# A change to a kernel

A Trainium2 kernel in raw Bass. Each change is traced through the code before it is run; then its result is given, and at the end why.

## The inputs

From the reference program:

~~~python
D_MODEL = 2048
BATCH = 1
SEQ = 256
DEPTH = 1
N_HEADS_MLA = 8
Q_LORA = 512
KV_LORA = 256
MLA_NOPE = 128
MLA_ROPE = 64
MLA_V = 128
MLA_QK = MLA_NOPE + MLA_ROPE
DIL_GROUPS = ((128, 1), (512, 4), (2048, 16))
N_DIL_GROUPS = len(DIL_GROUPS)
N_HEADS_DIL = 8
DIL_HEAD = 128
DIL_ROT = DIL_HEAD // 4
ROPE_THETA = 500000.0
D_FF = 5632
PLE_DIM = 256
EPS = 1e-6
Q_BLOCK = 128
NEG = -1e30
OFF_CQ = 0
OFF_CKV = OFF_CQ + Q_LORA
OFF_KR = OFF_CKV + KV_LORA
OFF_DIL = OFF_KR + MLA_ROPE
DIL_QKV = N_DIL_GROUPS * 3 * N_HEADS_DIL * DIL_HEAD
OFF_GATE = OFF_DIL + DIL_QKV
N_BRANCH = 2
D_IN = OFF_GATE + N_BRANCH * D_MODEL
kernel_name = "hybrid_mla_dilated_gated_macaron"
_drawn_inputs = setup_inputs
def setup_inputs(seed: int = 0) -> dict:
    key = jax.random.key(seed)
    ks = jax.random.split(key, 32)
    f32 = jnp.float32
    def nrm(k, shape, fan):
        return jax.random.normal(k, shape, f32) * fan ** -0.5
    def gain(k, shape):
        return 1.0 + 0.1 * jax.random.normal(k, shape, f32)
    Dp = DEPTH
    return {
        "x": jax.random.normal(ks[0], (BATCH, SEQ, D_MODEL), f32),
        "p": jax.random.normal(ks[1], (DEPTH, BATCH, SEQ, PLE_DIM), f32),
        "positions": jnp.arange(SEQ, dtype=jnp.int32)[None, :]
        + jax.random.randint(ks[2], (BATCH, 1), 0, 4096, dtype=jnp.int32),
        "g_ffn1": gain(ks[3], (Dp, D_MODEL)),
        "w1_gate": nrm(ks[4], (Dp, D_MODEL, D_FF), D_MODEL),
        "w1_up": nrm(ks[5], (Dp, D_MODEL, D_FF), D_MODEL),
        "w1_down": nrm(ks[6], (Dp, D_FF, D_MODEL), D_FF),
        "g_mix": gain(ks[7], (Dp, D_MODEL)),
        "w_in": nrm(ks[8], (Dp, D_MODEL, D_IN), D_MODEL),
        "g_cq": gain(ks[9], (Dp, Q_LORA)),
        "w_uq": nrm(ks[10], (Dp, Q_LORA, N_HEADS_MLA * MLA_QK), Q_LORA),
        "g_ckv": gain(ks[11], (Dp, KV_LORA)),
        "w_ukv": nrm(ks[12], (Dp, KV_LORA, N_HEADS_MLA * (MLA_NOPE + MLA_V)), KV_LORA),
        "g_q_mla": gain(ks[13], (Dp, MLA_QK)),
        "g_k_mla": gain(ks[14], (Dp, MLA_QK)),
        "g_q_dil": gain(ks[15], (Dp, N_DIL_GROUPS, DIL_HEAD)),
        "g_k_dil": gain(ks[16], (Dp, N_DIL_GROUPS, DIL_HEAD)),
        "w_br_mla": nrm(ks[17], (Dp, N_HEADS_MLA * MLA_V, D_MODEL), N_HEADS_MLA * MLA_V),
        "w_br_dil": nrm(ks[18], (Dp, N_HEADS_DIL * DIL_HEAD, D_MODEL), N_HEADS_DIL * DIL_HEAD),
        "w_o": nrm(ks[19], (Dp, D_MODEL, D_MODEL), D_MODEL),
        "g_ffn2": gain(ks[20], (Dp, D_MODEL)),
        "w2_gate": nrm(ks[21], (Dp, D_MODEL, D_FF), D_MODEL),
        "w2_up": nrm(ks[22], (Dp, D_MODEL, D_FF), D_MODEL),
        "w2_down": nrm(ks[23], (Dp, D_FF, D_MODEL), D_FF),
        "g_ple": gain(ks[24], (Dp, D_MODEL)),
        "w_ple_gate": nrm(ks[25], (Dp, D_MODEL, D_MODEL), D_MODEL),
        "w_ple_proj": nrm(ks[26], (Dp, PLE_DIM, D_MODEL), PLE_DIM),
    }
def setup_inputs(seed=0):
    import zlib
    import numpy as np
    out = dict(_drawn_inputs(seed))
    spreads = {}
    factors = {'g_cq': 6.361,
     'g_ckv': 4.235,
     'g_q_mla': 6.081,
     'g_k_mla': 6.695,
     'g_q_dil': 6.84,
     'g_k_dil': 7.211,
     'g_ple': 37.093,
     'g_ffn2': 3.411}
    for name, (base, spread) in spreads.items():
        noise = np.random.default_rng([zlib.crc32(name.encode()), seed]).standard_normal(out[name].shape)
        drawn = base * np.exp(spread * noise) if base else spread * noise
        out[name] = __import__('jax').numpy.asarray(drawn.astype(out[name].dtype))
    for name, factor in factors.items():
        out[name] = (out[name] * factor).astype(out[name].dtype)
    return out
~~~

## The kernel

This version passes the check below. Parts that the changes do not touch are left out, as marked.

~~~python
from contextlib import ExitStack
import concourse.bass as bass
from concourse import mybir
ALU = mybir.AluOpType
ACT = mybir.ActivationFunctionType
AX_X = mybir.AxisListType.X
F32 = mybir.dt.float32
F32R = mybir.dt.float32r
BF16 = mybir.dt.bfloat16
I32 = mybir.dt.int32
ds = bass.ds
P = 128
BANK = 512
SLOTS = 4
UNIT = 1024
EPS = 1e-6
PRIMED = 1
# ... lines 18 to 25 left out
        self.eng, self.sem, self.n, self.past = eng, sem, 0, 0
# ... lines 27 to 35 left out
def hybrid_layer(nc, out, x, p, positions, g_ffn1, w1_gate, w1_up, w1_down, g_mix, w_in, g_cq, w_uq,
# ... lines 37 to 39 left out
    _, S, D = x.shape
# ... lines 41 to 43 left out
    QK = g_q_mla.shape[1]
    GROUPS, HD = g_q_dil.shape[1:]
    NOPE = HD
    ROPE = QK - NOPE
    H = w_br_dil.shape[1] // HD
    ROT = HD // 4
    LAT = LQ + LKV + ROPE
    OFF_GATE = LAT + GROUPS * 3 * H * HD
    NF = inverse_frequencies.shape[1]
    T, KD, KF = S // P, D // P, FF // P
# ... lines 54 to 56 left out
    NG = LQ // P + LKV // P
    FFN_TURNS, FFN_BODY = FF // BANK, 2 * KD // 2
    MERGE_TURNS, MERGE_BODY = D // BANK, 2 * (KD // 2 + H // 2)
# ... lines 60 to 63 left out
    (U_GU1, U_DOWN1, U_LAT, U_V0, U_UQ, U_UKV, U_V1, U_QK, U_V2, U_MERGE, U_WO, U_GU2, U_DOWN2, U_PLE) = starts
    UNITS = sum(counts)
    DOWN_ORDER = (0, 1, 2, 11, 3, 4, 16, 5, 17, 6, 18, 7, 19, 8, 20, 9, 21, 10, 12, 13, 14, 15)
    DOWN_PAIRS = (11, 16, 17, 18, 19, 20, 21)
# ... lines 68 to 71 left out
    with ExitStack() as ctx:
        def sem(name):
            return ctx.enter_context(nc.semaphore(name))
        def sb(name, shape, dt=F32):
            return ctx.enter_context(nc.sbuf_tensor(name, shape, dt))
        ps = ctx.enter_context(nc.psum_tensor("ps", [P, 8, BANK], F32))
# ... lines 78 to 89 left out
        KB = 1024
# ... lines 91 to 93 left out
        def whole(name, where, shape, dt=F32):
            return nc.alloc_sbuf_tensor_at(name, shape, dt, offset=front + where)
        res = whole("res", 0, [P, T, D])
        hT = whole("hT", 16 * KB, [P, KD, 2, S], F32R)
        hTh, hTl = hT[:, :, 0, :], hT[:, :, 1, :]
# ... lines 99 to 101 left out
        def at(name, where, shape, dt=F32):
            size = 4
            for n in shape[1:]:
                size *= n
            assert where + size <= room, (name, where, size, room)
            return nc.alloc_sbuf_tensor_at(name, shape, dt, offset=base + where)
# ... lines 108 to 110 left out
        FH, FL = at("FH", 0, [P, 4, 3, P], F32R), at("FL", 6 * KB, [P, 4, 3, P], F32R)
        sums, ends = at("sums", 12 * KB, [P, 4, BANK]), at("ends", 20 * KB, [P, 4, BANK])
        TH, TL = at("TH", 28 * KB, [P, 4, BANK], F32R), at("TL", 36 * KB, [P, 4, BANK], F32R)
        whole_x, forms = at("whole_x", 28 * KB, [P, 3, 2, S]), at("forms", 36 * KB, [P, 4, 3, P])
# ... lines 115 to 117 left out
        for q in range(len(DOWN_PAIRS)):
            place, where = (at, 97 * KB) if q == 0 else (whole, 32 * KB + (q - 1) * 3 * KB) if q < 6 else (at, 92 * KB)
# ... lines 120 to 122 left out
        sg, gs = at("sg", 88 * KB, [P, T, BANK]), at("gs", 92 * KB, [P, T, BANK])
        junk = at("junk", 88 * KB, [P, UNIT])
        grow_1, grow_rest = at("grow_1", 16 * KB, [KD, P]), at("grow_rest", 17 * KB, [3 * KD + NG + 2, P])
        angle, turns, freq = (at(n, 96 * KB + 256 * j, [P, NF]) for j, n in enumerate(("angle", "turns", "freq")))
        pos_i, pos_f = at("pos_i", 96 * KB + 768, [P, T], I32), at("pos_f", 96 * KB + 800, [P, T])
        q_tok, kv_tok = at("q_tok", 0, [P, T, H * QK]), at("kv_tok", 16 * KB, [P, T, H * (NOPE + HD)])
        cTh, cTl = at("cTh", 32 * KB, [P, NG, S], F32R), at("cTl", 38 * KB, [P, NG, S], F32R)
        nT = at("nT", 32 * KB, [P, H, 2, S])
        rh = at("rh", 48 * KB, [P, T, 2, H, ROPE])
        rT = at("rT", 56 * KB, [P, 2, H // 2, S])
        sq = at("sq", 56 * KB, [P, H * QK])
        tmpA, tmpB = at("tmpA", 62 * KB, [P, H, ROPE // 2]), at("tmpB", 63 * KB, [P, H, ROPE // 2])
        k_rot = at("k_rot", 96 * KB, [P, T, ROPE])
        c_tok = at("c_tok", 88 * KB, [P, T, LAT])
        prob_m, pT_m = at("prob_m", 88 * KB, [P, 2, 2 * P]), at("pT_m", 90 * KB, [P, 2 * P])
        om = at("om", 0, [P, H, 2, S], F32R)
        omh, oml = om[:, :, 0, :], om[:, :, 1, :]
        qT, kT = at("qT", 16 * KB, [P, H, GROUPS, S]), at("kT", 40 * KB, [P, H, GROUPS, S])
        vd = at("vd", 64 * KB, [P, GROUPS, T * UNIT])
        tok = at("tok", 88 * KB, [P, T, UNIT])
        ropeA, ropeB = (at(n, 96 * KB + 512 * j, [P, H, ROT // 2]) for j, n in enumerate(("ropeA", "ropeB")))
        prob_d, pT_d = at("prob_d", 88 * KB, [P, 2, 6 * P]), at("pT_d", 94 * KB, [P, 6 * P])
        sg_first = at("sg_first", 97 * KB, [P, T, BANK])
        od = at("od", 16 * KB, [P, H, 2, S], F32R)
# ... lines 147 to 152 stand in the diff
        raw_in = [sem(f"raw_in{j}") for j in range(SLOTS)]
        hi_ready, lo_ready = sem("hi_ready"), sem("lo_ready")
        unit_done = sem("unit_done")
        x_first, x_in = sem("x_first"), [sem(f"x_in{j}") for j in range(4)]
        ident_in, row1_in, rows_in, consts_in, gains_in, p_in = (
            sem(n) for n in ("ident_in", "row1_in", "rows_in", "consts_in", "gains_in", "p_in"))
        ones_ready, gains_turned, gcol_ready, angles_ready, tables_ready = (
            sem(n) for n in ("ones_ready", "gains_turned", "gcol_ready", "angles_ready", "tables_ready"))
        ss_ready, var_ready, dev_ready, inv_ready = (sem(n) for n in ("ss_ready", "var_ready", "dev_ready", "inv_ready"))
        turned, tr_hi, tr_lo = sem("turned"), sem("tr_hi"), sem("tr_lo")
        sig_ready, am_ready, a_turned, a_raw, ah_ready, a_ready = (
            sem(n) for n in ("sig_ready", "am_ready", "a_turned", "a_raw", "ah_ready", "a_ready"))
        forms_raw, forms_hi, forms_ready, sums_ready, TH_ready, TL_ready, fast_done, p1_out, g1_free, ends_ready, ups_out, a_forms_raw, a_forms_hi, a_forms_ready, g1_out = (
            sem(n) for n in ("forms_raw", "forms_hi", "forms_ready", "sums_ready", "TH_ready", "TL_ready", "fast_done",
                             "p1_out", "g1_free", "ends_ready", "ups_out", "a_forms_raw", "a_forms_hi", "a_forms_ready", "g1_out"))
        res_ready = sem("res_ready")
        lat_tok, lat_ss, lat_var, lat_dev, lat_ready = (
            sem(n) for n in ("lat_tok", "lat_ss", "lat_var", "lat_dev", "lat_ready"))
        uq_tok, ukv_tok, uq_tok_1, ukv_tok_1 = (sem(n) for n in ("uq_tok", "ukv_tok", "uq_tok_1", "ukv_tok_1"))
        mla_sq, mla_var, mla_dev, mla_inv, mla_scaled, q_rotated, mla_ready, mla_turned, rT_q, rT_k, nT_even, nT_odd = (
            sem(n) for n in ("mla_sq", "mla_var", "mla_dev", "mla_inv", "mla_scaled", "q_rotated", "mla_ready",
                             "mla_turned", "rT_q", "rT_k", "nT_even", "nT_odd"))
        dil_tok, dil_sq, dil_ss, dil_var, dil_dev, dil_ready, dil_turned, dil_T, dil_v = (
            sem(n) for n in ("dil_tok", "dil_sq", "dil_ss", "dil_var", "dil_dev", "dil_ready", "dil_turned",
                             "dil_T", "dil_v"))
        score_done, masked, exp_done, prob_ready, prob_turned, pT_ready, pv_done, o_hi, o_lo = (
            sem(n) for n in ("score_done", "masked", "exp_done", "prob_ready", "prob_turned", "pT_ready",
# ... lines 180 to 185 stand in the diff
        dve_step = sem("dve_step")
        ssq = small[:, 0:4]
        var, dev, inv, nwt = (small[:, 4 + 2 * j:6 + 2 * j] for j in range(4))
        css, cvar, cdev, cinv, cnwt = (small[:, 12 + 4 * j:16 + 4 * j] for j in range(5))
        mss, mvar, mdev, minv, mnwt = (small[:, 32 + 32 * j:64 + 32 * j] for j in range(5))
        dss, dvar, ddev, dinv, dnwt = (small[:, 32 + 32 * j:48 + 32 * j] for j in range(5))
        s_max, s_bias, s_sum, s_inv = (small[:, 192 + 16 * j:208 + 16 * j] for j in range(4))
        kss_m = small[:, 10:12]
        FAST_TURNS, FAST_PAIRS = range(1, FFN_TURNS - 1), (1, 3, 5)
        def fast(n):
# ... lines 196 to 204 stand in the diff
            return K == KF and i < K and DOWN_ORDER[i // 2] in DOWN_PAIRS
        def fasts_down(r, half, i):
            return (r // 2) * FASTS + TURN_FASTS + half * len(DOWN_PAIRS) + DOWN_PAIRS.index(DOWN_ORDER[i // 2])
        def down_forms(r, c):
            return [(r // 2 * len(DOWN_PAIRS) + q, q, p) for q, p in enumerate(DOWN_PAIRS) if p // 2 == c]
        CHUNK_HIGHS = (4, 5, 6, 8, 9, 10, 12, 13)
        def left_blocks(K, k):
            if K == KF:
                return {39: (0,), 40: (1, 2), 41: (3,)}.get(k, ())
# ... lines 214 to 217 left out
        LAST = [(0, 0, BANK, 4), (0, BANK, UNIT, 5), (1, 0, BANK, 6), (1, BANK, BANK + S, 7), (1, BANK + S, UNIT, 0)]
# ... lines 219 to 222 left out
        def _(sp):
            def wide(n, j, w, k, c0, width=UNIT, waits=1):
                sp.wait_ge(lo_ready, n + waits - SLOTS)
                sp.dma_start(raw[:, j % SLOTS, 0:width], w[0, k * P:(k + 1) * P, ds(c0, width)])\
                  .then_inc(raw_in[j % SLOTS], 16)
            def square(n, j, w, k, c0, waits=1):
                if waits and not (isinstance(n, int) and n < SLOTS):
                    sp.wait_ge(lo_ready, n + waits - SLOTS)
                sp.dma_start(raw[:, j % SLOTS, :].rearrange("p (k c) -> p k c", k=2),
                             w[0, k * P:(k + 2) * P, ds(c0, BANK)].rearrange("(k p) c -> p k c", p=P))\
                  .then_inc(raw_in[j % SLOTS], 16)
            def load_x(quarter, c0=0, c1=BANK):
                landed = x_first if c1 == S else x_in[quarter]
                c0, c1 = quarter * BANK + c0, quarter * BANK + c1
                sp.dma_start(res[:, :, c0:c1], x[0, :, c0:c1].rearrange("(t p) c -> p t c", p=P))\
                  .then_inc(landed, 16)
            def load_gains():
                r0 = 0
                for g in (g_mix, g_ffn2, g_ple, g_cq, g_ckv, g_q_mla[:, 0:NOPE], g_k_mla[:, 0:NOPE]):
                    n = g.shape[1] // P
                    sp.dma_start(grow_rest[r0:r0 + n, :], g[0].rearrange("(k p) -> k p", p=P)).then_inc(rows_in, 16)
                    r0 += n
            def load_tables():
                sp.dma_start(freq[:, :], inverse_frequencies[0].partition_broadcast(P)).then_inc(consts_in, 16)
                with nc.allow_non_contiguous_dma(reason="256 positions"):
                    sp.dma_start(pos_i[:, :], positions[0].rearrange("(t p) -> p t", p=P)).then_inc(consts_in, 16)
                for dst, src in ((gq_mla, g_q_mla[0]), (gk_mla, g_k_mla[0])):
                    sp.dma_start(dst[:, :], src.partition_broadcast(P)).then_inc(gains_in, 16)
                for dst, src in ((gq_dil, g_q_dil[0]), (gk_dil, g_k_dil[0])):
                    sp.dma_start(dst[:, :, :], src.partition_broadcast(P)).then_inc(gains_in, 16)
# ... lines 253 to 269 left out
            def down(u0, w):
                for half in range(2):
                    for i in range(KF):
                        n, k, c0 = u0 + half * KF + i, place_in(KF, i), half * UNIT
                        waits = 2 if i % 2 == 0 and i >= SLOTS and fast_down(KF, i - SLOTS) else 1
                        if fast_down(KF, i):
                            square(n, i, w, k // 2 * 2, c0 + i % 2 * BANK, waits)
                        else:
                            wide(n, i, w, k, c0, UNIT, waits)
# ... lines 279 to 282 left out
            load_x(0, 0, S)
            gate_up(U_GU1, w1_gate, w1_up, 0)
            down(U_DOWN1, w1_down)
            for k in range(KD):
                wide(U_LAT + k, k, w_in, k, 0, LAT)
# ... lines 288 to 294 left out
            projection(U_V1, V_COLS + 3 * UNIT)
            projection(U_QK, Q_COLS)
            with sp.Fori(0, GROUPS - 1) as g:
                projection(U_QK + KD + g * (2 * KD), K_COLS + g * (3 * UNIT))
                projection(U_QK + 2 * KD + g * (2 * KD), Q_COLS + 3 * UNIT + g * (3 * UNIT))
            projection(U_QK + (2 * GROUPS - 1) * KD, K_COLS + (GROUPS - 1) * 3 * UNIT)
            projection(U_V2, V_COLS + (GROUPS - 1) * 3 * UNIT)
            j = 0
            for w, c0, K in ((w_in, OFF_GATE, KD), (w_in, OFF_GATE + D, KD), (w_br_mla, 0, H), (w_br_dil, 0, H)):
# ... lines 304 to 316 stand in the diff
            gate_up(U_GU2, w2_gate, w2_up, 1)
            down(U_DOWN2, w2_down)
            j = 0
            for h in range(2):
                for k in range(KD):
                    wide(U_PLE + j, j, w_ple_gate, k, h * UNIT)
                    j += 1
                for k in range(PLE // P):
                    wide(U_PLE + j, j, w_ple_proj, k, h * UNIT)
                    j += 1
            for t in range(T):
                sp.wait_ge(res_ready, PRIMED + 12 + t + 1)
                sp.dma_start(out[0, t * P:(t + 1) * P, 0:UNIT], res[:, t, 0:UNIT]).then_inc(out_done, 16)
            for n, (t, c0, c1, b) in enumerate(LAST):
                sp.wait_ge(out_ready, n + 1)
                sp.dma_start(out[0, t * P:(t + 1) * P, UNIT + c0:UNIT + c1], res[:, t, UNIT + c0:UNIT + c1])\
                  .then_inc(out_done, 16)
            sp.wait_ge(out_done, (T + len(LAST)) * 16)
        @block.gpsimd
        def _(pool):
            for s in (a_ready, res_ready, dil_turned, dil_T, dil_ready, m_ready, mprod_ready):
                pool.sem_inc(s, PRIMED)
            pool.memset(ones[:, :], 1.0).then_inc(ones_ready, 1)
        @block.tensor
        def _(pe):
# ... lines 342 to 349 left out
            def wide_unit(n, j, k, hi, lo, b0, width, K):
# ... lines 351 to 353 left out
                mm.then_inc(unit_done, 1)
            def square_unit(n, j, k, hi, lo, b0, K):
                pe.wait_ge(lo_ready, n + 1)
                s = j % SLOTS
                for t in range(T):
                    for kk in range(2):
                        xh, xl = (a[:, k + kk, t * P:(t + 1) * P] for a in (hi, lo))
                        c = slice(kk * BANK, (kk + 1) * BANK)
                        first, last = k + kk == 0, k + kk == K - 1
                        pe.matmul(ps[:, b0 + t, :], xh, wh[:, s, c], start=first, stop=False)
                        pe.matmul(ps[:, b0 + t, :], xh, wl[:, s, c], start=False, stop=False)
                        mm = pe.matmul(ps[:, b0 + t, :], xl, wh[:, s, c], start=False, stop=last)
                mm.then_inc(unit_done, 1)
            def turn_blocks(src, b0, done):
                for c in range(BANK // P):
                    for t in range(T):
                        c0 = (c % 2) * S + t * P
# ... lines 371 to 421 left out
            def fast_turn(u0, f, m):
                u, b0, b1 = u0 + m * FFN_BODY, free_bank(m), free_bank(m + 1)
# ... lines 424 to 427 left out
                for p in range(KD // 2):
# ... lines 429 to 438 left out
                    if p in FAST_PAIRS:
                        q = FAST_PAIRS.index(p)
                        forms = [(FH[:, a, q, :], FL[:, a, q, :]) for a in range(4)]
# ... lines 442 to 446 left out
            def fast_pair(n, j, p, hi, lo, forms, sum_hi, sum_lo, first, last, b0, c12, c21, b1, count):
                s, s1, ka, kb = j % SLOTS, (j + 1) % SLOTS, 2 * p, 2 * p + 1
                def product(bank, x, w, start, stop):
                    (xh, xl), (yh, yl) = x, w
                    pe.matmul(ps[:, bank, :], xh, yh, start=start, stop=False)
                    pe.matmul(ps[:, bank, :], xh, yl, start=False, stop=False)
                    return pe.matmul(ps[:, bank, :], xl, yh, start=False, stop=stop)
                def block(k, t):
                    return hi[:, k, t * P:(t + 1) * P], lo[:, k, t * P:(t + 1) * P]
                def weights(slot, c):
                    return wh[:, slot, c * BANK:(c + 1) * BANK], wl[:, slot, c * BANK:(c + 1) * BANK]
                S1, S3, S2, S4 = forms
                T1, T3, T2, T4 = ((sum_hi[:, a, :], sum_lo[:, a, :]) for a in range(4))
                pe.wait_ge(lo_ready, n + 1)
                product(b0, block(kb, 0), weights(s, 1), False, False)
                product(b1, block(ka, 0), weights(s, 0), first, last).then_inc(unit_done, 1)
                pe.wait_ge(lo_ready, n + 2)
                product(c12, S4, weights(s1, 1), False, False).then_inc(unit_done, 1)
                pe.wait_ge(TL_ready, 2 * count + 1)
                product(b1 + 2, S3, T3, first, last)
                product(b1 + 3, S1, T1, first, last)
                pe.wait_ge(TL_ready, 2 * count + 2)
                product(b1 + 1, S2, T2, first, last)
                product(c21, block(kb, 1), T4, False, False).then_inc(fast_done, 1)
# ... lines 471 to 582 left out
            def turn_heads(heads):
                for h in heads:
                    b, c0 = 4 + h % 4, h * (NOPE + HD)
# ... lines 586 to 597 left out
            for k in range(KD):
                if k == 10:
# ... lines 600 to 602 left out
                    for a in range(2):
                        for h2 in range(H // 2):
                            for t in range(T):
                                c0 = (h2 % 2) * S + t * P
# ... lines 607 to 624 left out
            def mla_values(h, t, m):
                c0 = h * (NOPE + HD) + NOPE
# ... lines 627 to 633 left out
            def qk_pass(s, a, u0, at_last=None):
                for k in range(KD):
                    if k == KD - 1 and at_last:
                        at_last()
                    if k == 11:
                        pe.wait_ge(dil_ready, PRIMED + 2 * s)
                        for h in range(H):
                            for t in range(T):
                                c0 = (4 - 4 * a) * BANK + h * S + t * P
# ... lines 643 to 646 left out
            with pe.Fori(0, GROUPS - 1) as g:
                pe.wait_ge(dil_T, PRIMED + 4 * g)
                qk_pass(2 * g + 1, 1, U_QK + KD + g * (2 * KD))
                pe.wait_ge(dil_T, PRIMED + 4 * g + 2)
                qk_pass(2 * g + 2, 0, U_QK + 2 * KD + g * (2 * KD))
            last = 2 * GROUPS - 1
            pe.wait_ge(dil_T, PRIMED + 2 * last - 2)
# ... lines 654 to 661 left out
            def first_scores():
                pe.wait_ge(dil_T, PRIMED + 4 * GROUPS)
                score(len(items), 0, dil_scores, 4)
            pe.wait_ge(dil_T, PRIMED + 2 * last)
            qk_pass(last + 1, 0, U_V2, first_scores)
            def first_gates(u):
# ... lines 668 to 670 left out
                    pe.wait_ge(gate_out, 1)
                square_unit(U_MERGE + u, u, 2 * (u % (KD // 2)), hTh, hTl, 2, KD)
            attention(len(items), dil_scores, dil_values, GROUPS, prob_d, pT_d, 4, 6, 0, first_gates)
            j = KD
            pe.wait_ge(masked, 2 * len(items))
            pe.wait_ge(pT_ready, 2 * len(items))
            for part, (hi, lo) in enumerate(((omh, oml), (odh, odl))):
                if part:
                    pe.wait_ge(o_lo, 2 * len(items))
# ... lines 680 to 705 stand in the diff
            down(U_DOWN2, aTh, aTl, KF, 3, a_ready, FFN_TURNS, lambda: last_a(1))
            j = 0
            for h in range(2):
                if h:
                    pe.wait_ge(psig_ready, 2)
                for k in range(KD):
                    if h == 0:
                        entry(3, k)
                        if k % 2 == 0:
                            pe.wait_ge(tr_lo, 2 * PAIRS[3] + k + 2)
                        if k == 10:
                            pe.wait_ge(p_in, 16)
                            pe.wait_ge(tr_lo, 2 * PAIRS[3] + KD)
                            for t in range(T):
                                for c in range(PLE // P):
                                    mm = pe.transpose(ps[:, 5, c * S + t * P:c * S + (t + 1) * P],
                                                      p_tok[:, t, c * P:(c + 1) * P], ident[:, :])
                            mm.then_inc(p_turned, 1)
                    wide_unit(U_PLE + j, j, k, hTh, hTl, 0, UNIT, KD)
# ... lines 725 to 745 left out
        def _(act):
# ... lines 747 to 757 left out
            def ahead(n, j):
                split(n + SLOTS, j)
# ... lines 760 to 762 left out
            def high(dst, g0, before, pairs, b0):
                for n, p in enumerate(pairs):
                    act.wait_ge(turned, before + p + 1)
                    for s in range(2):
                        k = 2 * p + s
                        act.activation(dst[:, k, :], ps[:, b0 + n, s * S:(s + 1) * S], ACT.Copy,
                                       scale=gcol[:, g0 + k:g0 + k + 1]).then_inc(tr_hi, 1)
# ... lines 770 to 792 left out
            def gate_up(u0, f):
                for n in range(FFN_TURNS * FFN_BODY):
                    m, v = divmod(n, FFN_BODY)
                    target = n + SLOTS
# ... lines 797 to 830 left out
            def half_split(n, j):
                s = j % SLOTS
                act.wait_ge(raw_in[s], 16 * (n // SLOTS + 1))
                act.wait_ge(unit_done, n - (SLOTS - 1))
                act.activation(wh[:, s, BANK:UNIT], raw[:, s, BANK:UNIT], ACT.Copy).then_inc(hi_ready, 1)
            def sums_high(count, src, dst):
                for a in range(2):
                    act.wait_ge(sums_ready, 2 * count + a + 1)
                    if count and a == 0:
                        act.wait_ge(fast_done, count)
                    act.activation(dst[:, 2 * a:2 * a + 2, :], src[:, 2 * a:2 * a + 2, :], ACT.Copy).then_inc(TH_ready, 1)
# ... lines 842 to 861 left out
            def turned_high(n, i, ready, dst, done):
                act.wait_ge(ready, n + 1)
                act.activation(dst[:, ds(i * 4, 4), :].rearrange("p k s -> p (k s)"), banks(6, UNIT), ACT.Copy)\
                   .then_inc(done, 1)
# ... lines 866 to 950 left out
            for t in range(T):
                for a, (c0, c1) in enumerate(((0, LQ), (LQ, LQ + LKV), (LQ + LKV, LAT))):
                    total = css[:, 2 * t + a:2 * t + a + 1] if a < 2 else kss_m[:, t:t + 1]
                    src = flat[:, 2 * t * BANK + c0:2 * t * BANK + c1]
# ... lines 955 to 973 left out
            for k in range(KD):
# ... lines 975 to 984 left out
                if k in (3, 4, 5, 6):
# ... lines 986 to 988 left out
                    for h in range(H):
                        c = (a * T + t) * H + h
                        src, step = ((q_tok, QK), (kv_tok, NOPE + HD))[a]
                        v = src[:, t, h * step:h * step + NOPE]
                        last = act.activation(v, v, ACT.Copy, scale=minv[:, c:c + 1])
# ... lines 994 to 998 left out
                if k in (11, 13):
                    for h in range((k - 11) * 2, (k - 11) * 2 + 4, 2):
                        act.wait_ge(mla_turned, 2 + h + 1)
                        for a in range(2):
                            ins = act.activation(nT[:, h, a, :], ps[:, 4 + h % 4, a * S:(a + 1) * S], ACT.Copy,
                                                 scale=gcol[:, 4 * KD + NG + a:4 * KD + NG + a + 1])
# ... lines 1005 to 1016 left out
            def follow(s, a, g, k):
                if k == 2:
                    root(dvar, ddev, dil_var, s + 1, dil_dev)
                if k == 11:
                    act.wait_ge(dil_turned, PRIMED + s + 1)
# ... lines 1022 to 1036 left out
            last = 2 * GROUPS - 1
# ... lines 1038 to 1041 left out
            for k in range(KD):
# ... lines 1043 to 1046 left out
                follow(last, 1, GROUPS - 1, k)
                if k == KD - 2:
                    exp(len(items), 0, prob_d, GROUPS, SCALE_DIL)
            def first_gates(u):
                ahead(U_MERGE + u, u)
                if u == KD // 2 - 1:
                    act.wait_ge(unit_done, U_MERGE + KD // 2)
                    for t in range(T):
                        last = act.activation(sg_first[:, t, :], ps[:, 2 + t, :], ACT.Copy, scale=inv[:, t:t + 1])
                    last.then_inc(gate_out, 1)
            attention(len(items), prob_d, pT_d, odh, GROUPS, SCALE_DIL, 6, 0, first_gates)
            def gate(b0, units, products):
                act.wait_ge(unit_done, units)
                act.wait_ge(mprod_ready, products)
                for t in range(T):
                    last = act.activation(sg[:, t, :], ps[:, b0 + t, :], ACT.Sigmoid, scale=inv[:, t:t + 1])
                last.then_inc(msig_ready, 1)
            act.wait_ge(gate_out, 1)
            act.activation(sg_first[:, :, :], sg_first[:, :, :], ACT.Sigmoid).then_inc(msig_ready, 1)
            for j in range(KD, MERGE_BODY):
                ahead(U_MERGE + j, j)
# ... lines 1068 to 1083 stand in the diff
            act.wait_ge(unit_done, U_PLE)
            act.dma_start(p_tok[:, :, :], p[0, 0].rearrange("(t p) c -> p t c", p=P)).then_inc(p_in, 16)
            j = 0
            for h in range(2):
                for k in range(KD + PLE // P):
                    if U_PLE + j + SLOTS < UNITS:
                        ahead(U_PLE + j, j)
                    if h == 0:
                        entry(3, k)
                    if h == 0 and k == 10:
                        act.wait_ge(p_turned, 1)
                        act.activation(pTh[:, :, :], ps[:, 5, :].rearrange("p (k s) -> p k s", s=S), ACT.Copy).then_inc(p_hi, 1)
                    if k == KD - 1:
                        act.wait_ge(unit_done, U_PLE + j + 1)
                        if h == 0:
                            act.wait_ge(inv_ready, 4)
                        for t in range(T):
                            if h:
                                act.wait_ge(res_ready, PRIMED + 12 + t + 1)
                            act.activation(sgp[:, t, :], banks(2 * t, UNIT), ACT.Sigmoid, scale=inv[:, t:t + 1])\
# ... lines 1104 to 1106 left out
        def _(dve):
            chain = Chain(dve, dve_step)
            def split(n, j):
                dve.wait_ge(hi_ready, n + 1)
                dve.tensor_tensor(wl[:, j % SLOTS, :], raw[:, j % SLOTS, :], wh[:, j % SLOTS, :].bitcast(F32),
                                  ALU.subtract).then_inc(lo_ready, 1)
            def ahead(n, j):
                split(n + SLOTS, j)
# ... lines 1115 to 1120 left out
            def rest(dst, hi, g0, before, pairs, b0):
                for n, p in enumerate(pairs):
                    dve.wait_ge(tr_hi, 2 * (before + p) + 2)
                    for s in range(2):
                        k = 2 * p + s
                        dve.scalar_tensor_tensor(out=dst[:, k, :], in0=ps[:, b0 + n, s * S:(s + 1) * S],
                                                 scalar=gcol[:, g0 + k:g0 + k + 1], in1=hi[:, k, :].bitcast(F32),
                                                 op0=ALU.mult, op1=ALU.subtract).then_inc(tr_lo, 1)
# ... lines 1129 to 1138 left out
            def gate_up(u0, f):
                for n in range(FFN_TURNS * FFN_BODY):
                    m, v = divmod(n, FFN_BODY)
                    target = n + SLOTS
# ... lines 1143 to 1168 left out
            def make_forms(f, step):
                hi, lo = (hT[:, 0:3 * KD // 4, a, :].rearrange("p (q k) s -> p q k s", k=4)[:, :, 2:4, :].bitcast(F32)
                          for a in range(2))
                A11, A12 = (whole_x[:, :, k, 0:P] for k in range(2))
                A21, A22 = (whole_x[:, :, k, P:S] for k in range(2))
                S1, S3, S2, S4 = (forms[:, a, :, :] for a in range(4))
# ... lines 1175 to 1187 left out
            def half_split(n, j):
                s = j % SLOTS
                dve.wait_ge(hi_ready, n + 1)
                dve.tensor_tensor(wl[:, s, BANK:UNIT], raw[:, s, BANK:UNIT], wh[:, s, BANK:UNIT].bitcast(F32),
                                  ALU.subtract).then_inc(lo_ready, 1)
            def sums_of(n, s, count, dst, free, halves):
                if count:
                    dve.wait_ge(free, halves * count)
                dve.wait_ge(raw_in[s + 1], 16 * (n // SLOTS + 1))
                B11_B12 = raw[:, s:s + 2, 0:BANK]
                B12_B22 = raw[:, s + 1, :].rearrange("p (a c) -> p a c", a=2)
                dve.tensor_tensor(dst[:, 0:2, :], B12_B22, B11_B12, ALU.subtract).then_inc(sums_ready, 1)
                dve.wait_ge(sums_ready, 2 * count + 1)
                chain(dve.tensor_tensor(dst[:, 2, :], raw[:, s + 1, BANK:UNIT], dst[:, 0, :], ALU.subtract))
                dve.tensor_tensor(dst[:, 3, :], raw[:, s, BANK:UNIT], dst[:, 2, :], ALU.subtract).then_inc(sums_ready, 1)
            def sums_rest(count, src, hi, dst):
                for a in range(2):
                    dve.wait_ge(TH_ready, 2 * count + a + 1)
                    dve.tensor_tensor(dst[:, 2 * a:2 * a + 2, :], src[:, 2 * a:2 * a + 2, :],
                                      hi[:, 2 * a:2 * a + 2, :].bitcast(F32), ALU.subtract).then_inc(TL_ready, 1)
            def first_ends(f, m):
# ... lines 1209 to 1211 left out
                both = ends[:, 3, :].unsqueeze(1).to_broadcast([P, 2, BANK])
                chain(dve.tensor_tensor(ends[:, 1:3, :], ps[:, b1 + 2:b1 + 4, :], both, ALU.add))
                dve.tensor_tensor(ends[:, 3, :], ps[:, b1 + 3, :], ends[:, 1, :], ALU.add).then_inc(g1_free, 1)
            def turn_ends(units, m):
                dve.wait_ge(unit_done, units)
                b0 = free_bank(m)
# ... lines 1218 to 1231 left out
            def chunk_forms(f, i):
                for count, q, p in down_forms(2 * f + 1, i):
# ... lines 1234 to 1236 left out
                    A11, A21, A12, A22 = (aR[:, 2 * p + k, t * P:(t + 1) * P] for k in range(2) for t in range(T))
                    S1, S3, S2 = (forms_d[q][:, a, :] for a in range(3))
# ... lines 1239 to 1271 left out
            def turned_rest(n, i, ready, dst, hi, done):
                dve.wait_ge(ready, n + 1)
                block = (dst[:, ds(i * 4, 4), :], hi[:, ds(i * 4, 4), :])
                lo, hi = (b.rearrange("p k s -> p (k s)") for b in block)
                dve.tensor_tensor(lo, banks(6, UNIT), hi.bitcast(F32), ALU.subtract).then_inc(done, 1)
# ... lines 1277 to 1468 left out
            def follow(s, a, g, k):
# ... lines 1470 to 1479 left out
                for t in range(T):
# ... lines 1481 to 1487 left out
                    if k == 4 + 2 * t:
# ... lines 1489 to 1491 left out
                        dve.wait_ge(dil_ready, PRIMED + 2 * s + t)
# ... lines 1493 to 1506 left out
            last = 2 * GROUPS - 1
            for k in range(KD):
                ahead(U_QK + last * KD + k, k)
                follow(last - 1, 0, GROUPS - 1, k)
            for k in range(KD):
                if k == KD - 1:
                    v_tile(GROUPS - 1, 0)
                if k < KD - 1:
                    ahead(U_V2 + k, k)
                follow(last, 1, GROUPS - 1, k)
# ... lines 1517 to 1519 left out
            attention(len(items), prob_d, dil_mask, odl, odh, GROUPS, SCALE_DIL, 4, 0,
                      lambda u: ahead(U_MERGE + u, u))
            def product(n, b0, src, dst, units):
                dve.wait_ge(msig_ready, n)
                dve.wait_ge(unit_done, units)
                both = "p t c -> p (t c)"
                dve.tensor_tensor(dst[:, :, :].rearrange(both), banks(b0, UNIT), src[:, :, :].rearrange(both), ALU.mult)\
                   .then_inc(mprod_ready, 1)
# ... lines 1528 to 1535 stand in the diff
                    product(1, 4, sg_first, gs, U_MERGE + j + 1)
# ... lines 1537 to 1554 stand in the diff
            j = 0
            for h in range(2):
                for k in range(KD + PLE // P):
                    if U_PLE + j + SLOTS < UNITS:
                        ahead(U_PLE + j, j)
                    if h == 0:
                        entry(3, k)
                    if h == 0 and k == 10:
                        dve.wait_ge(p_hi, 1)
                        dve.tensor_tensor(pTl[:, :, :], ps[:, 5, :].rearrange("p (k s) -> p k s", s=S),
                                          pTh[:, :, :].bitcast(F32), ALU.subtract).then_inc(p_lo, 1)
                    j += 1
                if h == 0:
                    dve.wait_ge(unit_done, U_PLE + j)
                    for t in range(T):
                        dve.wait_ge(psig_ready, t + 1)
                        part, dst = sgp[:, t, :], res[:, t, 0:UNIT]
                        dve.tensor_tensor(part, part, banks(4 + 2 * t, UNIT), ALU.mult).then_inc(psig_used, 1)
                        dve.wait_ge(psig_used, t + 1)
                        dve.tensor_tensor(dst, dst, part, ALU.add).then_inc(res_ready, 1)
            for n, (t, c0, c1, b) in enumerate(LAST):
                dve.wait_ge(last_done, n + 1)
                dve.wait_ge(psig_ready, T + t + 1)
                part, dst = sgp[:, t, c0:c1], res[:, t, UNIT + c0:UNIT + c1]
# ... lines 1579 to 1581 left out
                dve.tensor_tensor(dst, dst, part, ALU.add).then_inc(out_ready, 1)
# ... lines 1583 to 1586 left out
    P, NEG, THETA = 128, -1e30, 500000.0
# ... lines 1588 to 1616 left out
~~~

## The check

Each version is built for the chip and then run in the instruction-level simulator with its race detector on. The run must end, and the outputs must be finite and agree with the reference within bounds. A version can fail by a data race, a semaphore race, a deadlock, NaN or inf, wrong values, a read of memory that it has not written, or a refusal by the build. The simulator fills memory that was never written with NaN and refuses most reads of bytes that still belong to an earlier tile.

## Change 1, to the kernel above

~~~diff
--- before.py
+++ after.py
@@ -147,6 +147,12 @@
         odh, odl = od[:, :, 0, :], od[:, :, 1, :]
         mTh, mTl = at("mTh", 48 * KB, [P, KD, S], F32R), at("mTl", 64 * KB, [P, KD, S], F32R)
         am = at("am", 80 * KB, [P, T, BANK])
+        ends_m = at("ends_m", 84 * KB, [P, 4, BANK])
+        TH_m, TL_m = at("TH_m", 32 * KB, [P, 4, BANK], F32R), at("TL_m", 40 * KB, [P, 4, BANK], F32R)
+        sums_m = at("sums_m", 40 * KB, [P, 4, BANK])
+        whole_m, forms_m = at("whole_m", 32 * KB, [P, 3, 2, S]), at("forms_m", 40 * KB, [P, 4, 3, P])
+        FH_m = at("FH_m", 96 * KB, [P, 4, 3, P], F32R)
+        FL_m = [at(f"FL_m{a}", where * KB, [P, 2, 3, P], F32R) for a, where in enumerate((60, 76))]
         sgp = at("sgp", 0, [P, T, UNIT])
         p_tok = at("p_tok", 16 * KB, [P, T, PLE])
         pTh, pTl = at("pTh", 18 * KB, [P, PLE // P, S], F32R), at("pTl", 20 * KB, [P, PLE // P, S], F32R)
@@ -180,6 +186,8 @@
                              "pv_done", "o_hi", "o_lo"))
         gate_out, msig_ready, mprod_ready, m_sum, m_turned, mh_ready, m_ready = (
             sem(n) for n in ("gate_out", "msig_ready", "mprod_ready", "m_sum", "m_turned", "mh_ready", "m_ready"))
+        m_forms_raw, m_forms_hi, m_forms_ready, m_p1_out, m_g1_free, m_ends = (
+            sem(n) for n in ("m_forms_raw", "m_forms_hi", "m_forms_ready", "m_p1_out", "m_g1_free", "m_ends"))
         p_turned, p_hi, p_lo, psig_ready, psig_used, last_done, last_used, out_ready, out_done = (
             sem(n) for n in ("p_turned", "p_hi", "p_lo", "psig_ready", "psig_used", "last_done", "last_used",
                              "out_ready", "out_done"))
@@ -196,9 +204,17 @@
             m, v = divmod(n, FFN_BODY)
             return n < FFN_TURNS * FFN_BODY and m in FAST_TURNS and v // 2 in FAST_PAIRS
         TURN_FASTS = len(FAST_TURNS) * len(FAST_PAIRS)
-        FASTS = TURN_FASTS + 2 * len(DOWN_PAIRS)
+        FFN_FASTS = TURN_FASTS + 2 * len(DOWN_PAIRS)
+        MERGE_PAIRS, GATES = (2, 4, 6), 2 * (KD // 2)
+        FASTS = FFN_FASTS + (MERGE_TURNS - 1) * len(MERGE_PAIRS)
         def fasts(f, m, index=0):
             return f * FASTS + (m - 1) * len(FAST_PAIRS) + index
+        def fast_merge(n):
+            i, v = divmod(n - U_MERGE, MERGE_BODY)
+            return 1 <= i < MERGE_TURNS and v < GATES and v // 2 in MERGE_PAIRS
+        def fasts_merge(n):
+            i, v = divmod(n - U_MERGE, MERGE_BODY)
+            return FFN_FASTS + (i - 1) * len(MERGE_PAIRS) + MERGE_PAIRS.index(v // 2)
         def place_in(K, i):
             return 2 * DOWN_ORDER[i // 2] + i % 2 if K == KF else i
         def fast_down(K, i):
@@ -304,13 +320,15 @@
                 for k in range(0, K, 2):
                     square(U_MERGE + j, j, w, k, c0)
                     j += 1
-            with sp.Fori(1, MERGE_TURNS) as i:
-                j = 0
-                for w, c0, K in ((w_in, OFF_GATE, KD), (w_br_mla, 0, H), (w_in, OFF_GATE + D, KD), (w_br_dil, 0, H)):
-                    for k in range(0, K, 2):
-                        waits = 2 if j == KD // 2 - 1 else 0 if j == KD // 2 else 1
-                        square(U_MERGE + i * MERGE_BODY + j, j, w, k, c0 + i * BANK, waits)
-                        j += 1
+            for i in range(1, MERGE_TURNS):
+                for v in range(GATES):
+                    n = U_MERGE + i * MERGE_BODY + v
+                    square(n, v, w_in, v // 2 * 2, OFF_GATE + v % 2 * D + i * BANK,
+                           2 if fast_merge(n - SLOTS) and n % 2 == 0 else 1)
+                for part, w in enumerate((w_br_mla, w_br_dil)):
+                    for k in range(0, H, 2):
+                        v = GATES + part * (H // 2) + k // 2
+                        square(U_MERGE + i * MERGE_BODY + v, v, w, k, i * BANK)
             with sp.Fori(0, 2) as i:
                 for k in range(KD):
                     wide(U_WO + i * KD + k, k, w_o, k, i * UNIT)
@@ -680,26 +698,35 @@
                 for k in range(0, H, 2):
                     square_unit(U_MERGE + j, j, k, hi, lo, 4 + 2 * part, H)
                     j += 1
-            with pe.Fori(1, MERGE_TURNS) as i:
-                j = 0
-                for part, (src, K, b0) in enumerate(((hT, KD, 0), (om, H, 4), (hT, KD, 2), (od, H, 6))):
-                    if part == 0:
-                        pe.wait_ge(msig_ready, 2 * i - 1)
-                    if part == 1:
-                        pe.wait_ge(mprod_ready, PRIMED + 2 * i - 1)
-                    if part == 2:
-                        pe.wait_ge(msig_ready, 2 * i)
-                    if part == 3:
+            for i in range(1, MERGE_TURNS):
+                u = U_MERGE + i * MERGE_BODY
+                if i == 1:
+                    pe.wait_ge(msig_ready, 2)
+                else:
+                    pe.wait_ge(m_ends, 2 * (i - 1))
+                for p in range(KD // 2):
+                    if p == MERGE_PAIRS[0]:
+                        pe.wait_ge(m_forms_ready, 1)
                         pe.wait_ge(mprod_ready, PRIMED + 2 * i)
                         pe.wait_ge(m_ready, PRIMED + i)
-                    for k in range(0, K, 2):
-                        if part == 1 and k == 0:
+                    if p in MERGE_PAIRS:
+                        q = MERGE_PAIRS.index(p)
+                        forms = [(FH_m[:, a, q, :], FL_m[a // 2][:, a % 2, q, :]) for a in range(4)]
+                        fast_pair(u + 2 * p, 2 * p, p, hTh, hTl, forms, TH_m, TL_m, q == 0, q == len(MERGE_PAIRS) - 1,
+                                  0, 2, 1, 4, fasts_merge(u + 2 * p))
+                    else:
+                        square_unit(u + 2 * p, 2 * p, 2 * p, hTh, hTl, 0, KD)
+                        if p == 0:
                             pe.wait_ge(m_sum, i)
                             pe.wait_ge(m_ready, PRIMED + i - 1)
                             turn_blocks(gs, 6, m_turned)
-                        square_unit(U_MERGE + i * MERGE_BODY + j, j, k, src[:, :, 0, :], src[:, :, 1, :], b0, K)
-                        j += 1
-            pe.wait_ge(msig_ready, 2 * MERGE_TURNS)
+                        square_unit(u + 2 * p + 1, 2 * p + 1, 2 * p, hTh, hTl, 2, KD)
+                pe.wait_ge(m_g1_free, i)
+                for part, (hi, lo) in enumerate(((omh, oml), (odh, odl))):
+                    for k in range(0, H, 2):
+                        v = GATES + part * (H // 2) + k // 2
+                        square_unit(u + v, v, k, hi, lo, 4 + 2 * part, H)
+            pe.wait_ge(m_ends, 2 * (MERGE_TURNS - 1))
             down(U_WO, mTh, mTl, KD, 2, m_ready, 0, last_m)
             gate_up(U_GU2, 1)
             pe.wait_ge(sig_ready, 2 * T * FFN_TURNS)
@@ -1068,16 +1095,32 @@
                 if j == KD:
                     act.wait_ge(prob_turned, 2 * len(items))
                     gate(2, U_MERGE + KD, PRIMED)
-            with act.Fori(0, MERGE_TURNS - 1) as i:
-                for j in range(MERGE_BODY):
-                    n = U_MERGE + MERGE_BODY + i * MERGE_BODY + j
-                    ahead(n, j)
-                    if j == KD // 2 - 1:
-                        gate(0, n + 1, PRIMED + 2 * i + 2)
-                    if j == KD // 2:
-                        turned_high(i, i, m_turned, mTh, mh_ready)
-                    if j == MERGE_BODY // 2 + KD // 2 - 1:
-                        gate(2, n + 1, PRIMED + 2 * i + 3)
+                if j == MERGE_BODY - 3:
+                    act.wait_ge(m_forms_raw, 1)
+                    act.wait_ge(mprod_ready, PRIMED + 1)
+                    act.activation(FH_m[:, :, :, :], forms_m[:, :, :, :], ACT.Copy).then_inc(m_forms_hi, 1)
+            for i in range(1, MERGE_TURNS):
+                for v in range(MERGE_BODY):
+                    n = U_MERGE + i * MERGE_BODY + v
+                    target = n + SLOTS
+                    if fast_merge(target) and target % 2:
+                        half_split(target, target)
+                        sums_high(fasts_merge(target), sums_m, TH_m)
+                    else:
+                        ahead(n, v)
+                    if v == 0:
+                        turned_high(i - 1, i - 1, m_turned, mTh, mh_ready)
+                    if v == 2 * MERGE_PAIRS[-1] + 1:
+                        act.wait_ge(fast_done, fasts_merge(n) + 1)
+                        act.wait_ge(mprod_ready, PRIMED + 2 * i)
+                        act.activation(ends_m[:, 0, :], ps[:, 4, :], ACT.Copy).then_inc(m_p1_out, 1)
+                    if v == GATES + 1:
+                        for a in range(2):
+                            act.wait_ge(m_ends, 2 * (i - 1) + a + 1)
+                            for t in range(T):
+                                last = act.activation(ends_m[:, 2 * a + t, :], ends_m[:, 2 * a + t, :], ACT.Sigmoid,
+                                                      scale=inv[:, t:t + 1])
+                            last.then_inc(msig_ready, 1)
             down(U_WO, KD, 2, last_m)
             gate_up(U_GU2, 1)
             down(U_DOWN2, KF, 3, lambda k: last_a(1, k))
@@ -1528,8 +1571,40 @@
             def merged(i):
                 dve.wait_ge(mprod_ready, PRIMED + 2 * i + 2)
                 dve.tensor_tensor(gs[:, :, :], gs[:, :, :], am[:, :, :], ALU.add).then_inc(m_sum, 1)
+            def merge_forms(step):
+                hi, lo = (hT[:, 4:KD, a, :].rearrange("p (q k) s -> p q k s", k=4)[:, :, 0:2, :].bitcast(F32)
+                          for a in range(2))
+                A11, A12 = (whole_m[:, :, k, 0:P] for k in range(2))
+                A21, A22 = (whole_m[:, :, k, P:S] for k in range(2))
+                S1, S3, S2, S4 = (forms_m[:, a, :, :] for a in range(4))
+                if step == 0:
+                    chain(dve.tensor_tensor(whole_m[:, :, :, :], hi, lo, ALU.add))
+                if step == 1:
+                    chain(dve.tensor_tensor(S1, A21, A22, ALU.add))
+                    dve.tensor_tensor(S3, A11, A21, ALU.subtract)
+                if step == 2:
+                    chain(dve.tensor_tensor(S2, S1, A11, ALU.subtract))
+                    dve.tensor_tensor(S4, A12, S2, ALU.subtract).then_inc(m_forms_raw, 1)
+                if step == 6:
+                    dve.wait_ge(m_forms_hi, 1)
+                    for a in range(2):
+                        low = dve.tensor_tensor(FL_m[a][:, :, :, :], forms_m[:, 2 * a:2 * a + 2, :, :],
+                                                FH_m[:, 2 * a:2 * a + 2, :, :].bitcast(F32), ALU.subtract)
+                    low.then_inc(m_forms_ready, 1)
+            def first_ends_m(i):
+                dve.wait_ge(m_p1_out, i)
+                chain(dve.tensor_tensor(ends_m[:, 3, :], ps[:, 5, :], ends_m[:, 0, :], ALU.add))
+                both = ends_m[:, 3, :].unsqueeze(1).to_broadcast([P, 2, BANK])
+                chain(dve.tensor_tensor(ends_m[:, 1:3, :], ps[:, 6:8, :], both, ALU.add))
+                dve.tensor_tensor(ends_m[:, 3, :], ps[:, 7, :], ends_m[:, 1, :], ALU.add).then_inc(m_g1_free, 1)
+            def turn_ends_m(units):
+                dve.wait_ge(unit_done, units)
+                for a in range(2):
+                    dve.tensor_tensor(ends_m[:, 2 * a:2 * a + 2, :], ps[:, 2 * a:2 * a + 2, :],
+                                      ends_m[:, 2 * a:2 * a + 2, :], ALU.add).then_inc(m_ends, 1)
             for j in range(KD, MERGE_BODY):
                 ahead(U_MERGE + j, j)
+                merge_forms(j - KD)
                 if j == KD + H // 2 - 1:
                     dve.wait_ge(pv_done, 2 * len(items))
                     dve.wait_ge(prob_turned, 2 * len(items))
@@ -1537,18 +1612,29 @@
                 if j == MERGE_BODY - 1:
                     product(2, 6, sg, am, U_MERGE + j + 1)
             merged(0)
-            with dve.Fori(0, MERGE_TURNS - 1) as i:
-                for j in range(MERGE_BODY):
-                    n = U_MERGE + MERGE_BODY + i * MERGE_BODY + j
-                    ahead(n, j)
-                    if j == KD // 2:
-                        turned_rest(i, i, mh_ready, mTl, mTh, m_ready)
-                    if j == MERGE_BODY // 2 - 1:
-                        dve.wait_ge(m_turned, i + 1)
-                        product(2 * i + 3, 4, sg, gs, n + 1)
-                    if j == MERGE_BODY - 1:
-                        product(2 * i + 4, 6, sg, am, n + 1)
-                merged(i + 1)
+            for i in range(1, MERGE_TURNS):
+                for v in range(MERGE_BODY):
+                    n = U_MERGE + i * MERGE_BODY + v
+                    target = n + SLOTS
+                    if fast_merge(target) and target % 2:
+                        half_split(target, target)
+                        sums_rest(fasts_merge(target), sums_m, TH_m, TL_m)
+                    else:
+                        ahead(n, v)
+                    if v == 0:
+                        turned_rest(i - 1, i - 1, mh_ready, mTl, mTh, m_ready)
+                    if fast_merge(target) and target % 2 == 0:
+                        sums_of(target + 1, target % SLOTS, fasts_merge(target), sums_m, fast_done, 1)
+                    if v == 2 * MERGE_PAIRS[-1] + 1:
+                        first_ends_m(i)
+                    if v == GATES:
+                        turn_ends_m(n)
+                    if v == GATES + H // 2 - 1:
+                        dve.wait_ge(m_turned, i)
+                        product(2 * i + 1, 4, ends_m[:, 0:2, :], gs, n + 1)
+                    if v == MERGE_BODY - 1:
+                        product(2 * i + 2, 6, ends_m[:, 2:4, :], am, n + 1)
+                merged(i)
             down(U_WO, KD, 2, 1.0, last_m)
             gate_up(U_GU2, 1)
             down(U_DOWN2, KF, 3, 0.5, lambda k: last_a(1, k))
~~~

### Trace

1. The hunks, in order.
 - SBUF names: ends_m 84–92 KB, TH_m 32–40, TL_m and sums_m both 40–48, whole_m 32–38, forms_m 40–46, FH_m 96–102, FL_m 60–63 and 76–79.
 - Six new semaphores (m_forms_raw to m_ends).
 - FASTS grows by 3·3 = 9; fast_merge and fasts_merge are added.
 - SP: the merge loop is unrolled, with the two gates' weights interleaved.
 - PE: unrolled merge turns with fast_pair on banks 0–2 and 4–7.
 - ACT: FH_m split, half_split, sums_high, the P1 copy, sigmoids into ends_m.
 - DVE: merge_forms, first_ends_m, turn_ends_m, new operands for product.

2. Numbers: KD=16, H=8, MERGE_TURNS=4, MERGE_BODY=24, GATES=16. Fast units are v = 4,5, 8,9, 12,13, so their slots are 0 and 1 when U_MERGE is a multiple of 4, which `n // SLOTS` beside `j % SLOTS` already needs. The total stays 24 units a turn, so later starts do not move.

3. Algebra. SP loads even v from the first gate and odd v from the second, rows 2p and 2p+1. Thus slot s holds B11|B21 and s+1 holds B12|B22. sums_of gives B12−B11, B22−B12, B22−T1, B21−T2: T1, T3, T2 and minus T4, in the order that fast_pair unpacks. merge_forms takes `hT[:, 4:KD...]` in groups of four, 0:2, giving k = 4,5, 8,9, 12,13, which are pairs 2, 4, 6. S1=A21+A22, S3=A11−A21, S2=S1−A11, S4=A12−S2. Banks: A12·B21 to 0, S4·B22 to 2 (second gate, t=0), A22·T4 to 1, P1 to 4, S2T2 to 5, S3T3 to 6, S1T1 to 7. ACT's copy makes ends 0 = P1; first_ends_m makes ends 3 = U2, then ends 1 = U3 and ends 2 = U2+S1T1, then ends 3 = ps7+U3. turn_ends_m adds banks 0..3 in the same order (C11, C21, C12, C22). The values are right.

4. PSUM flags. p=0 is a square unit for each gate, so banks 0–3 get start there; the fast products use start=False; p=7 gives stop. Bank 4 to 7 products start at q=0 and stop at q=2. om and od then start afresh after `pe.wait_ge(m_g1_free, i)`. That count follows DVE's reads of 5–7 and, through m_p1_out, ACT's read of 4. No group is cleared in the middle.

5. Are banks free at each turn? For i=1 `msig_ready, 2` covers the first turn's gate reads of 2 and 3; the o_lo wait precedes the last printed merge units of turn 0, covering pv's banks 0 and 1. For i>1 `m_ends, 2*(i-1)` covers 0–3. Before p=2, mprod_ready PRIMED+2i covers product's reads of 4–7, and m_ready PRIMED+i covers the transposed blocks in 6 and 7, since turned_rest(i−1) raises it to exactly that. turn_blocks at p=0 waits m_sum i, which follows the previous turn's product from 6. Closed.

6. Weight slots. Could SP overwrite raw before the sums are read? For v=8, n−4 is fast and even, so waits=2 asks for lo_ready n−2, which includes the half_split of v=5. DVE issues sums_of at v=0 and that half_split at v=1; the Trainium skill's PSUM page calls the VectorE queue strict FIFO. For v=9, lo_ready n−3 covers v=5 likewise. half_split writes only BANK:UNIT of slot s1, and fast_pair reads only weights(s1, 1). Even-slot reloads on ACT wait unit_done, incremented after the last read of slot s.

7. The alias sums_m/TL_m: does TL overwrite a sum before ACT reads it? `dve.wait_ge(TH_ready, 2 * count + a + 1)` orders each half, and the write is at the same addresses as its in0. Rewriting sums_m waits `fast_done` ≥ count, when PE has finished TL_m. Counts: FFN1 gives FFN_FASTS = 27+14 = 41; merge counts are 41..49; FFN2 starts at FASTS = 50. fasts and fasts_down use the new FASTS. No gap.

8. New regions and their earlier owners. whole_m and forms_m lie over qT and kT; DVE starts them after its dilated attention loop, which ends after the last masks, hence after the last scores. FL_m1 at 76 KB lies over vd: step 6 is j=22, after DVE's `pv_done, 2 * len(items)` at j=19. FH_m lies over sg_first and pT_d: ACT waits mprod_ready PRIMED+1, raised by product(1), which reads sg_first after that pv_done wait. FL_m at 60 and 76 sits in blocks 12–14 of mTh and mTl; turns 1–3 write blocks 0–11, and last_m's block waits on a transposition that PE issues after the last fast pair. ends_m covers sg at 88–92; ACT's first write waits mprod_ready PRIMED+2, after product(2) read sg. FFN2's TH and TL at 28–44 KB are guarded by fast_done.

9. TH_m over whole_m: whole_m's last DVE read precedes the sums, and ACT waits for sums_ready. TL_m over forms_m: both readers are finished at step 6, before DVE's first sums_of.

10. Deadlock, first turn: ACT at j=21 needs DVE's j=18 and j=19; j=19 needs unit 20 done, whose split is DVE's j=15. DVE's j=22 then needs ACT's. No cycle. Turn i, v=0: PE transposes after unit 0 with m_sum i already due; ACT turned_high, DVE turned_rest, then sums_of. v=1: ACT sums_high, DVE sums_rest. v=4: sums_of waits fast_done of pair 4/5, whose splits and TL were made by v=1. v=13: ACT waits the third pair, whose TL was made at v=9. PE's v=16 waits m_g1_free from DVE's v=13. ACT's sigmoid at v=17 needs turn_ends_m at DVE's v=16, which waits for units through v=15. product at v=19 needs msig 2i+1, and units through 19. All move.

11. ends_m reuse: ACT's copy in turn i waits mprod PRIMED+2i, after both products that read ends_m; DVE's first_ends_m waits m_p1_out, which that copy raises. gs is rewritten after m_turned i. The removed final wait for msig_ready becomes `m_ends, 2*(MERGE_TURNS-1)`, which frees banks 0–3.

12. Operands: each new DVE instruction has one PSUM input at most; writes are SBUF, fp32 or F32R. Space: FH_m ends at 102 KB, 1 KB past sg_first; `room` is in left-out lines, so the total cannot be formed. Chain's class is left out also; its uses follow the printed pattern.

13. Weighing: no fault is met. The riskiest access is sums_m sharing TL_m's bytes, closed by fast_done ≥ count and the TH_ready waits; the unseen room limit remains. The forecast is a pass.

Verdict before the run: it passes the check (chance of passing: 82 in 100).

### Result

The version failed with a data race.

~~~text
RaceCondition: Single-core race (core 0)
READ(raw_51) without proper synchronization with prior op WRITE(raw_51) that updates raw_in0 to 1920, but this READ only waited on raw_in0 >= 1904. The prior op is SDMA packets on HWDGE queue of SP (qSPDynamicHW) engines 0,1,2,3,4,5,6,7,8,9,10,11,12,13,14,15 (#496 on engine 0).
Prior Instruction I-1252 :  SP DMACopy wait:S[lo_ready]>=473 out=[dt.float32@raw_51_set:[[4096, 128], [512, 2], [1, 512]]] in=[dt.float32@in_w_br_mla_set+512:[[2048, 128], [262144, 2], [1, 512]]] queue=qSPDynamicHW mode=Copy oob_is_err=True cce_op=AluOpType.bypass single_packet=False ant_dge_precooked=True  update:S[raw_in0]+=16
Current Instruction I-20663 : DVE TensorTensor wait:S[raw_in1]>=1904 out=[dt.float32@sums_m_131_set:[[2048, 128], [1, 1024]]] in=[dt.float32@raw_51_set+1024:[[4096, 128], [1, 1024]], dt.float32@raw_51_set:[[4096, 128], [1024, 2], [1, 512]]] op=AluOpType.subtract  update:S[sums_ready]++1
~~~

## Trying a fix

The prior write is SP's load from `w_br_mla` that raises raw_in0 to 1920, so n // 4 + 1 = 120 and its wait 473 is n - 3: n = 476, which is v = 16 of turn 1 with U_MERGE = 436. The DVE read waits raw_in1 >= 1904, so it is `sums_of(473, 0, ...)`, issued at v = 8 for units 472 and 473. DVE's `ahead` raises lo_ready to 473 just before that read, so SP may refill slot 0 under it. The added branch-weight line `square(U_MERGE + i * MERGE_BODY + v, v, w, k, i * BANK)` keeps waits=1, although unit 472 is fast and even. Step 6 checked only gate loads. The repair must ask for lo_ready 474, from the `half_split` queued after the sums. The gate loop's own condition supplies it in every turn.

~~~diff
--- before.py
+++ after.py
@@ -329,5 +329,6 @@
                     for k in range(0, H, 2):
                         v = GATES + part * (H // 2) + k // 2
-                        square(U_MERGE + i * MERGE_BODY + v, v, w, k, i * BANK)
+                        n = U_MERGE + i * MERGE_BODY + v
+                        square(n, v, w, k, i * BANK, 2 if fast_merge(n - SLOTS) and n % 2 == 0 else 1)
             with sp.Fori(0, 2) as i:
                 for k in range(KD):
~~~

Only v = 16 gets waits=2 in this loop, so SP waits for DVE's `half_split` at v = 9, behind both sums. That split needs unit 473's load, which SP issued earlier, so no cycle arises. Unit 477 already waits for 474. No count or space changes. The remaining risk is a fault later in turn 1 or in the reuse of the new regions after the merge, which this race hid; the recount of banks, flags and aliases meets none. Chance of passing: 85 in 100.

The patched version passed the check.

The pass confirms the cause: the only lines that differ make SP wait for one more count before the first branch load. In turns 1 to 3 SP issues that load only after the `half_split` of the last fast pair, the next DVE instruction after the sums that it has to follow. The printed lines show no other reload to mend, and the patched version was not run on a chip.

## Why change 1 failed

The deciding rule is the Trainium skill's DMA page: any semaphore wait of a DMA happens on the issuing sequencer before dispatch, so only SP's own wait can hold the reload back. Before the change the split was the last DVE read of a merge slot, so `waits=1` sufficed; `sums_of` added a later one. A chip could read branch weights into the sums: harm is possible, not run.

The trace in hindsight. Step 6 asked the right question, "Could SP overwrite raw before the sums are read?", but tested only `v` = 8 and 9. Both lie inside `for v in range(GATES)`, whose condition covers them. The last fast pair is 12 and 13, so its slots are reloaded in the separate branch loop, which passed no `waits` argument.

Carrying the same arithmetic on to `v` = 16 would have shown the gap: the default `waits=1` of the kernel's `square` asks for lo_ready n - 3, which the split of `v` = 12 gives before the sums read that slot.

Step 13 named the sums_m/TL_m sharing as riskiest and concluded "no fault is met"; the unsafe reload was of raw itself.

To carry over. When a ring slot gains a reader after the increment that frees it, check the wait of every later reload, including the first reload issued by the next loop after the last such slot.
